# A change to a kernel

A Trainium2 kernel in Tile. Each change is traced through the code before it is run; then its result is given, and at the end why.

## The inputs

From the reference program:

~~~python
D_MODEL = 4096
BATCH = 1
SEQ = 256
DEPTH = 1
MIX_WIDTH = D_MODEL
CONV_WIDTH_CH = MIX_WIDTH // 2
ATTN_HEADS = 16
HEAD_DIM = 128
ATTN_WIDTH = ATTN_HEADS * HEAD_DIM
CONV_KERNEL = 31
DILATED_PATTERNS = ((128, 1), (512, 4), (2048, 16))
ATTN_BLOCK = 128
REL_BUCKETS = 32
REL_MAX_DISTANCE = 1024
NORM_EPS = 1e-6
LN_EPS = 1e-5
NEG_INF = -1e30
IN_SPLITS = (CONV_WIDTH_CH, CONV_WIDTH_CH, CONV_WIDTH_CH,
             ATTN_WIDTH, ATTN_WIDTH, ATTN_WIDTH, ATTN_WIDTH)
IN_WIDTH = sum(IN_SPLITS)
kernel_name = "hybrid_conformer_conv_dilated_window_attn_encoder"
_drawn_inputs = setup_inputs
def setup_inputs(seed: int = 0) -> dict:
    key = jax.random.key(seed)
    ks = jax.random.split(key, 12)
    f32 = jnp.float32
    x = jax.random.normal(ks[0], (BATCH, SEQ, D_MODEL), f32)
    norm_g = 1.0 + 0.02 * jax.random.normal(ks[1], (DEPTH, D_MODEL), f32)
    w_in = jax.random.normal(ks[2], (DEPTH, D_MODEL, IN_WIDTH), f32) * D_MODEL ** -0.5
    q_norm_g = 1.0 + 0.02 * jax.random.normal(ks[3], (DEPTH, HEAD_DIM), f32)
    k_norm_g = 1.0 + 0.02 * jax.random.normal(ks[4], (DEPTH, HEAD_DIM), f32)
    rel_bias = 0.5 * jax.random.normal(ks[5], (REL_BUCKETS, ATTN_HEADS), f32)
    conv_w = jax.random.normal(ks[6], (DEPTH, CONV_KERNEL, CONV_WIDTH_CH), f32) * CONV_KERNEL ** -0.5
    conv_b = 0.02 * jax.random.normal(ks[7], (DEPTH, CONV_WIDTH_CH), f32)
    conv_ln_g = 1.0 + 0.02 * jax.random.normal(ks[8], (DEPTH, CONV_WIDTH_CH), f32)
    conv_ln_b = 0.02 * jax.random.normal(ks[9], (DEPTH, CONV_WIDTH_CH), f32)
    w_out = jax.random.normal(ks[10], (DEPTH, MIX_WIDTH, D_MODEL), f32) * MIX_WIDTH ** -0.5
    return {"x": x, "norm_g": norm_g, "w_in": w_in, "q_norm_g": q_norm_g, "k_norm_g": k_norm_g,
            "rel_bias": rel_bias, "conv_w": conv_w, "conv_b": conv_b, "conv_ln_g": conv_ln_g,
            "conv_ln_b": conv_ln_b, "w_out": w_out}
def setup_inputs(seed=0):
    import zlib
    import numpy as np
    out = dict(_drawn_inputs(seed))
    spreads = {}
    factors = {'norm_g': 7.086,
     'q_norm_g': 8.0,
     'k_norm_g': 8.0,
     'conv_b': 5.978,
     'conv_ln_g': 8.0,
     'conv_ln_b': 8.0}
    for name, (base, spread) in spreads.items():
        noise = np.random.default_rng([zlib.crc32(name.encode()), seed]).standard_normal(out[name].shape)
        drawn = base * np.exp(spread * noise) if base else spread * noise
        out[name] = __import__('jax').numpy.asarray(drawn.astype(out[name].dtype))
    for name, factor in factors.items():
        out[name] = (out[name] * factor).astype(out[name].dtype)
    return out
~~~

## The kernel

This version passes the check below. Parts that the changes do not touch are left out, as marked.

~~~python
import math
from collections import deque
from contextlib import ExitStack
import numpy as np
import concourse.bass as bass
import concourse.tile as tile
from concourse import mybir
from concourse._compat import with_exitstack
F32 = mybir.dt.float32
F32R = mybir.dt.float32r
AF = mybir.ActivationFunctionType
ALU = mybir.AluOpType
AX = mybir.AxisListType
P = 128
S = 256
D = 4096
KT = D // P
NH = 16
DH = 128
CW = 2048
TAPS = 31
MID = TAPS // 2
NORM_EPS = 1e-6
LN_EPS = 1e-5
SCALE = DH ** -0.5
NEG = -1e30
RB = 32
NDEL = 2 * S
PRODUCT = 227
FILL, SAVED = ((0.97, 0.85), (1.0, 0.97)), (700, 1500)
RAW = 3
LANDING = 8500
QUEUED = 2000
SETTLED = 3000
CP_MIN = 900
C4 = 16
X_LOAD = {0: 12, 1: 16, 3: 20, 5: 24, 6: 28}
X_SQUARE = {4: 4, 5: 0, 6: 8, 7: 12, 8: 16, 9: 20, 10: 24, 11: 28}
N_SPLIT, N_WAIT = 10, 3
EVAC_TABLE = {"conv": AF.Sigmoid, "agv": AF.Silu, "gate": AF.Silu}
C_VAL, C_GLU, C_GATE, C_Q, C_K, C_V, C_AG = (2048 * i for i in range(7))
GROUPS = [("conv", cb, C_GLU + 512 * cb, C_VAL + 512 * cb) for cb in range(4)]
# ... lines 43 to 48 left out
N_IN = len(GROUPS)
GROUPS += [("out", og, 1024 * og, 1024 * og + 512) for og in range(4)]
FUSED_IN = range(1, 9)
SUMS = (2, 4, 6, 8, 10, 12, 13)
FUSED = [SUMS if g in FUSED_IN else () for g in range(N_IN)]
# ... lines 54 to 57 left out
ORDERS = N_IN * [range(16)]
ORDERS += [(8, 9, 10, 11, 12, 13, 14, 0, 15, 1, 4, 2, 5, 3, 6, 7)]
ORDERS += 3 * [(8, 9, 0, 10, 1, 11, 2, 12, 3, 13, 4, 14, 5, 6, 15, 7)]
W_SLOTS, W_MORE = 4, 4
VECS = {"conv_b": 0, "ln_g": 16, "ln_b": 32, "q_g": 48, "k_g": 49}
def _relative():
    bucket, pattern = np.zeros(NDEL, np.int64), np.zeros(NDEL, np.float32)
    half, exact, dmax = RB // 2, RB // 4, 1024
    for m in range(NDEL):
# ... lines 67 to 70 left out
        else:
# ... lines 72 to 75 left out
            )
            b = min(b, half - 1)
        b += half if d > 0 else 0
        bucket[m] = b
# ... lines 80 to 82 left out
NONE, ONE, TWO = ((0, 0),), ((1, 0),), ((0, 2), (1, 0))
class Lane:
    def __init__(self, width, engines=(0, 1)):
        self.gens = deque()
        self.width = width
        self.engines = engines
    def add(self, gen):
        self.gens.append(gen)
    def step(self, left, spend):
        spent = 0
        for gen in list(self.gens)[: self.width]:
            if any(left[i] <= 0 for i in self.engines):
                break
            try:
                cost = next(gen) or 0
            except StopIteration:
                self.gens.remove(gen)
                continue
            cost = cost if isinstance(cost, tuple) else (cost, 0)
            spend(*cost)
# ... lines 103 to 115 left out
):
    nc = tc.nc
    xs = x[0].rearrange("(s p) d -> p s d", p=P)
    state = {"side": "side", "taps": True, "held": 0}
    const = ctx.enter_context(tc.tile_pool(name="const", bufs=1))
    sb = ctx.enter_context(tc.tile_pool(name="sb", bufs=1))
    ps = ctx.enter_context(tc.tile_pool(name="ps", bufs=1, space=bass.MemoryType.PSUM))
    def t4(name):
        return sb.tile([P, 4, 256], F32, tag="c4", bufs=C4, name=name)
    def t2(name):
        return sb.tile([P, 512], F32, tag="t2", bufs=5, name=name)
    def h2(name):
        return t2(name).rearrange("p (a b) -> p a b", a=2)
    def side(name):
        state["held"] += 1
        return ps.tile([P, 512], F32, tag=state["side"], bufs=4, name=name)
    ones = const.tile([P, P], F32, name="ones")
    nc.vector.memset(ones, 1.0 / CW)
    def rsqrt(src, shape, mul, eps, name, wait=True):
        n = int(np.prod(shape[1:]))
        tag, bufs = ("rs_small", 6) if n <= 32 else ("rs_big", 5)
        width = [P, S + 2] if tag == "rs_big" else shape
        v, r, t = (
            sb.tile(width, F32, tag=tag, bufs=bufs, name=name + i)[:, : shape[1]] for i in "vrt"
        )
        cost = 160 + n
        nc.vector.tensor_scalar(v, src, mul, eps, op0=ALU.mult, op1=ALU.add)
        yield cost
        if wait:
            yield from settled()
        nc.scalar.activation(r, v, AF.Sqrt)
        yield 0, 1400 + n
        if wait:
            yield from settled()
        nc.vector.reciprocal(r, r)
        nc.vector.tensor_mul(t, r, r)
        yield 3 * cost
        nc.vector.tensor_mul(t, t, v)
        nc.vector.tensor_scalar(t, t, -0.5, 1.5, op0=ALU.mult, op1=ALU.add)
        nc.vector.tensor_mul(r, r, t)
        yield 3 * cost
        return r
    warm = const.tile([P, 1], F32, name="warm")
    first_x = const.tile([P, KT + S], F32, name="first_x")
    g_cols = first_x[:, 0:KT]
    vec_cols = const.tile([P, 50], F32, name="vec_cols")
    def col(nm, i=0):
        return vec_cols[:, VECS[nm] + i : VECS[nm] + i + 1]
    n_pairs = KT // 2
    groups, n_in = GROUPS, N_IN
    NG = len(groups)
    left, now = [0, 0], [0]
    def spend(dve, act=0):
        left[0] -= dve
        left[1] -= act
    def landing(more=0):
        end = now[0] + LANDING + more
        while now[0] < end:
            yield
    def settled():
        end = now[0] + SETTLED
        while now[0] < end:
            yield
    def credit(ns):
        for i in range(2):
            left[i] += FILL[state["taps"]][i] * ns
        now[0] += ns
    raw_tiles = {}
    def load_pair(j, cuts=(0, 2048), between=None):
        g, jj = divmod(j, n_pairs)
        if g >= NG:
            return
        jj = ORDERS[g][jj]
        if groups[g][0] == "out":
            jj = (jj + n_pairs // 2) % n_pairs
        rt = sb.tile([P, 2048], F32, tag="raw", bufs=RAW, name=f"raw{j}")
# ... lines 192 to 197 left out
    def new_pair(j, nm):
        return [
            sb.tile([P, 2, S], F32R, tag=f"x{part}", bufs=n_pairs, name=f"{nm}{part}{j}")
            for part in "hl"
        ]
    raw_pairs = {}
    xT = {}
    def load_xT(k0, n, queue, tile_=None, at=0):
        t = t4(f"xT{k0}") if tile_ is None else tile_
        queue.dma_start(
            t[:, at : at + n, :].rearrange("p a b -> p (a b)"),
            x_cols[:, KT + S * k0 : KT + S * (k0 + n)],
        )
        for i in range(n):
            xT[k0 + i] = t[:, at + i, :]
        return t
    x_tiles = {}
    def sum_squares():
        total = t4("squares")
        for i, k0 in enumerate(X_SQUARE.values()):
            t = t4(f"sq{k0}") if i else total
            if k0:
                nc.scalar.activation(t, x_tiles[k0], AF.Square)
            else:
                nc.scalar.activation(t[:, 0, :], xT[0], AF.Square)
                nc.scalar.activation(t[:, 1:, :], x_tiles[0][:, :3, :], AF.Square)
            spend(0, 1055)
            yield
            if i:
                nc.vector.tensor_add(total, total, t)
                spend(1225)
        total = flat(total)
# ... lines 230 to 235 left out
    def split_x(k):
        j, i = divmod(k, 2)
        if j not in raw_pairs:
            raw_pairs[j] = new_pair(j, "x")
        h, l = (t[:, i, :] for t in raw_pairs[j])
        src = xT[k]
        nc.scalar.activation(h, src, AF.Copy, scale=g_cols[:, k : k + 1])
        nc.vector.scalar_tensor_tensor(
            l, src, g_cols[:, k : k + 1], h.bitcast(F32), op0=ALU.mult, op1=ALU.subtract
        )
        xh[k], xl[k] = h, l
        spend(480, 500)
# ... lines 248 to 273 left out
    def both(j):
        k0 = 2 * j // 4 * 4
        return x_tiles[k0][:, 2 * j - k0 : 2 * j - k0 + 2, :] if k0 else None
    split_gens = deque()
    def split_more(forced=False):
        for gen in list(split_gens)[: 2 if forced else N_SPLIT]:
            if left[0] <= 0 and not forced:
                break
            cost = next(gen, None)
            if cost is None:
                split_gens.remove(gen)
            else:
                spend(*(cost if isinstance(cost, tuple) else (cost,)))
    def x_sums(j):
        yield from block_sums(
            j, src_of=xT, parts=(xnh, xnl), out=xsum, name="xs", small=j in SUMS[5:]
        )
    def block_sums(j, src_of, parts, out, name, small=False):
        a11, a21, a12, a22 = (by_block(src_of[2 * j + k])[:, s] for k in range(2) for s in range(2))
        t = t2(f"{name}_{j}")
        s1, s2, s3, s4 = (
            t[:, P * i : P * i + P].rearrange("p (a i) -> p a i", a=4) for i in range(4)
        )
        nc.vector.tensor_sub(s1, a21, a22)
        nc.vector.tensor_sub(s2, s1, a11)
        yield 580
        nc.vector.tensor_sub(s3, a11, a21)
        nc.vector.tensor_add(s4, a12, s2)
        yield 580
        if small:
            both = [sb.tile([P, 512], F32R, tag="toep", bufs=4, name=f"{name}p{j}{i}") for i in "hl"]
        else:
            both = sb.tile([P, 2, 512], F32R, tag="c4", bufs=C4, name=f"{name}p{j}")
            both = both[:, 0], both[:, 1]
        nc.scalar.copy(both[0], t)
        yield 0, 620
        nc.vector.tensor_sub(both[1], t, both[0].bitcast(F32))
        names = {f"s{i + 1}": [b[:, P * i : P * i + P] for b in both] for i in range(4)}
        names["a11"] = [m[2 * j][:, :P] for m in parts]
        names["a12"] = [m[2 * j + 1][:, :P] for m in parts]
        names["a22"] = [m[2 * j + 1][:, P:] for m in parts]
        out[j] = names
        yield 690
    def by_block(ap):
        if len(ap.shape) == 3:
            return ap.rearrange("p t (s a i) -> p (t s) a i", s=2, a=4)
        return ap.rearrange("p (s a i) -> p s a i", s=2, a=4) if len(ap.shape) == 2 else ap
    def finish_rstd(total):
        pm = side("rms")
        nc.tensor.matmul(pm[:, :S], ones, total, start=True, stop=True)
        for i in range(2):
            nc.tensor.matmul(
                pm[:, S + i : S + i + 1], total[:, P * i : P * i + P], ones[:, 0:1],
                start=True, stop=True,
            )
        yield
        steps = rsqrt(pm[:, : S + 2], [P, S + 2], CW / D, NORM_EPS, "rx", wait=False)
        cost = next(steps)
        state["held"] -= 1
        yield cost
        r = yield from steps
        state["rstd_row"] = r[:, :S]
        state["rstd"] = [r[:, S + i : S + i + 1] for i in range(2)]
    gqk = const.tile([P, 1], F32, name="gqk")
    wT = const.tile([P, 16, TAPS], F32, name="wT")
    bias_dram = tc.dram_tile([NH, NDEL], F32, name="bias_dram")
    def setup_gen():
        for _ in range(8):
            yield
        nc.sync.dma_start(vec_cols, vecs)
        nc.sync.dma_start(wT.rearrange("p a b -> p (a b)"), conv_w)
        for _ in range(4):
            yield
        nc.vector.tensor_mul(gqk, col("q_g"), col("k_g"))
        yield
        tb = t4("tb").rearrange("p a b -> p (a b)")[0:NH, :]
        nc.sync.dma_start(tb, bias_rows)
        for _ in range(4):
            yield
        nc.vector.tensor_add(tb[:, :NDEL], tb[:, :NDEL], tb[:, NDEL:])
        nc.sync.dma_start(bias_dram, tb[:, :NDEL])
        yield 600
    def woven(ap):
        return ap.rearrange("p (a b) -> p b a", a=2)
    def twice(ap):
        return bass.AP(tensor=ap.tensor, offset=ap.offset, ap=[ap.ap[0], [0, 2], *ap.ap[1:]])
    aT, cT, mixA = {}, {}, {}
    conv_ready = {}
    def to_dram(srcs, n, name):
        ds = []
        for i, src in enumerate(srcs):
            ds.append(tc.dram_tile([P, 4 * n], F32, name=f"{name}d{i}"))
            nc.gpsimd.dma_start(ds[i], src)
        return ds
    def from_dram(ds, dsts, n):
        for d, dst in zip(ds, dsts):
            for b in range(4):
                nc.gpsimd.dma_start(
                    dst[32 * b : 32 * b + 32, :].rearrange("p (a n) -> p a n", a=4),
                    bass.AP(
                        tensor=d.tensor,
                        offset=d.offset + b * n,
                        ap=[[4 * n, 32], [P * n, 4], [1, n]],
                    ),
                )
    def through_dram(srcs, dsts, n, name, more=QUEUED):
        ds = to_dram(srcs, n, name)
        yield from landing(more - QUEUED)
        from_dram(ds, dsts, n)
        yield from landing(more)
    def flat(tile_):
        return tile_.rearrange("p a b -> p (a b)")
    def turn_blocks(tiles, name):
        out = []
        for i, tile_ in enumerate(tiles):
            tmp = flat(t4(f"{name}{i}"))
            view = tmp.rearrange("p (b t s i) -> p s t b i", b=4, t=4, s=2)
            for s in range(2):
                nc.vector.transpose(
                    view[:, s],
                    flat(tile_)[:, 512 * s : 512 * s + 512].rearrange(
                        "p (t b x) -> p t b x", t=4, b=4
                    ),
                )
                yield 700
            out.append(tmp)
        return out
    def turn_far(tiles, name):
        tmps = yield from turn_blocks(tiles, name)
        yield from through_dram(tmps, [flat(t) for t in tiles], 256, name)
    def near(far, name, **scale):
        t = t4(name)
        nc.scalar.activation(
            t.rearrange("p t (s a i) -> p (t s) a i", s=2, a=4),
            flat(far).rearrange("p (a t s i) -> p (t s) a i", a=4, t=4, s=2),
            AF.Copy, **scale,
        )
        return t
    def far_view(tile_):
        return flat(tile_).rearrange("p (a t s i) -> p (t s) a i", a=4, t=4, s=2)
    def turned(tile_):
        v = far_view(tile_)
        return [v[:, 2 * t : 2 * t + 2] for t in range(4)]
    a_dram = {}
    def glu_post(cb, a):
        yield
        tmps = yield from turn_blocks([a], f"turn_a{cb}")
        a_dram[cb] = to_dram(tmps, 256, f"turn_a{cb}")
        yield from landing()
        conv_ready[cb] = True
    def fetch_gen(cb):
        while cb not in conv_ready:
            yield
        far = t4(f"far_a{cb}")
        from_dram(a_dram[cb], [flat(far)], 256)
        yield from landing()
        aT[cb] = near(far, f"a{cb}")
        yield 0, 1150
    taps, made = deque(), deque()
    cps = deque((const.tile([P, 4, S], F32, name=f"cp{i}"), 0) for i in range(2))
    def conv_range(k):
        return k - MID, max(0, MID - k), min(S, S + MID - k)
    def conv_products(cb):
        while cb not in cT:
            yield
        a = aT[cb]
        while taps and taps[-1][0] == cb:
            if not cps or cps[0][1] > now[0]:
                yield
                continue
            _, k = taps.pop()
            cp, _ = cps.popleft()
            sh, lo, hi = conv_range(k)
            for t in range(4):
                nc.scalar.activation(
                    cp[:, t, lo:hi], a[:, t, lo + sh : hi + sh], AF.Copy,
                    scale=wT[:, 4 * cb + t, k : k + 1],
                )
                if t == 3:
                    made.append((k, cp, now[0] + SETTLED))
                if t % 2:
                    yield 0, 1020
    conv = {"n": 0, "until": 0}
    def add_by_transfer():
        if state["taps"] or not made or max(made[0][2], conv["until"]) > now[0]:
            return
        k, cp, _ = made.popleft()
        _, lo, hi = conv_range(k)
        nc.gpsimd.dma_start(conv["sum"][:, :, lo:hi], cp[:, :, lo:hi], accum_op=ALU.add)
        conv["until"] = now[0] + LANDING + QUEUED
        cps.append((cp, conv["until"]))
        conv["n"] -= 1
    conv_first = {}
    def center_gen(cb):
        while cb not in aT:
# ... lines 469 to 481 left out
    def conv_gen(cb):
        while cb not in conv_first:
            yield
        a = aT[cb]
        cT[cb] = c = conv["sum"] = conv_first[cb]
        order = sorted((k for k in range(TAPS) if k != MID), key=lambda k: abs(k - MID))
        taps.extend((cb, k) for k in order)
        conv["n"] = len(order)
        while conv["n"] or conv["until"] > now[0]:
            if left[0] <= 0 or conv["until"] > now[0]:
                yield
            elif state["taps"] and made and made[0][2] <= now[0]:
                k, cp, _ = made.popleft()
                _, lo, hi = conv_range(k)
                nc.vector.tensor_add(c[:, :, lo:hi], c[:, :, lo:hi], cp[:, :, lo:hi])
                cps.append((cp, now[0] + SETTLED))
                conv["n"] -= 1
                yield 1225
            elif taps and left[0] > (0 if state["taps"] else 400):
                _, k = taps.popleft()
                sh, lo, hi = conv_range(k)
                conv["n"] -= 1
                for t in range(4):
                    nc.vector.scalar_tensor_tensor(
                        c[:, t, lo:hi], a[:, t, lo + sh : hi + sh],
                        wT[:, 4 * cb + t, k : k + 1], c[:, t, lo:hi],
                        op0=ALU.mult, op1=ALU.add,
                    )
                    yield 470
            else:
                yield
            if conv["n"] == 6 and cb < 3 and cb + 1 not in fetched:
                fetched.add(cb + 1)
                fetch_lane.add(fetch_gen(cb + 1))
        conv_done[cb] = True
    fetched = set()
    conv_done = {}
    def bcast4(ap):
        return bass.AP(tensor=ap.tensor, offset=ap.offset, ap=[ap.ap[0], [0, 4], [1, S]])
    def channel_mean(srcs, name, tot=None):
        tot = t4(name + "tot") if tot is None else tot
        for i, src in enumerate(srcs[1:]):
            nc.vector.tensor_add(tot, srcs[0] if i == 0 else tot, src)
            yield 1220
        flat = tot.rearrange("p a b -> p (a b)")
        for n in (512, 256):
            nc.vector.tensor_add(flat[:, :n], flat[:, :n], flat[:, n : 2 * n])
            yield 160 + n
        tot = flat[:, :S]
        yield from settled()
        while not state["side"]:
            yield
        pm = side(name + "pm")
        nc.tensor.matmul(pm[:, :S], ones, tot, start=True, stop=True)
        yield
        return pm
    ln_done = {}
    def ln_gen():
        while 3 not in conv_done:
            yield
        pm = yield from channel_mean([cT[cb] for cb in range(4)], "mu")
        mu = sb.tile([P, S + 2], F32, tag="rs_big", bufs=5, name="mu")[:, :S]
        nc.scalar.copy(mu, pm[:, :S])
        state["held"] -= 1
        yield 0, 400
        yield from settled()
        for cb in range(4):
            nc.vector.tensor_sub(cT[cb], cT[cb], bcast4(mu))
            yield 1220
        yield from settled()
        sq = [t4(f"sq{cb}") for cb in range(4)]
        for cb in range(4):
            while left[1] <= 0:
                yield
            nc.scalar.activation(sq[cb], cT[cb], AF.Square)
            yield 0, 1050
        yield from settled()
        pv = yield from channel_mean(sq, "va", sq[0])
        steps = rsqrt(pv[:, :S], [P, S], 1.0, LN_EPS, "rc")
        cost = next(steps)
        state["held"] -= 1
        yield cost
        r = yield from steps
        for cb in range(4):
            nc.vector.tensor_mul(cT[cb], cT[cb], bcast4(r))
            yield 1220
        yield from settled()
        for cb in range(4):
            for t in range(4):
                ch = 4 * cb + t
                while left[1] <= 0:
                    yield
                nc.scalar.activation(
                    cT[cb][:, t, :], cT[cb][:, t, :], AF.Silu,
                    bias=col("ln_b", ch), scale=col("ln_g", ch),
                )
                yield 0, 600
            ln_done[cb] = True
    mix_ready, mix_pairs = {}, {}
    g_dram = {}
    def gate_post(cb, g):
        yield
        tmps = yield from turn_blocks([g], f"turn_g{cb}")
        g_dram[cb] = to_dram(tmps, 256, f"turn_g{cb}")
    def gated_gen():
        while 3 not in conv_done:
            yield
        for cb in range(4):
            g = t4(f"far_g{cb}")
            from_dram(g_dram[cb], [flat(g)], 256)
            yield from landing()
            while cb not in ln_done:
                yield
            c = by_block(cT[cb])
            nc.vector.tensor_mul(c, c, far_view(g))
            for t in range(4):
                mix_ready[NH + 4 * cb + t] = c[:, 2 * t : 2 * t + 2]
            for j in range(2):
                mix_pairs[NH // 2 + 2 * cb + j] = c[:, 4 * j : 4 * j + 4]
            yield 1225
    def ag_post(hg, ag):
        yield
        yield from turn_far([ag], f"turn_ag{hg}")
        mixA[hg] = ag
    vt, qt, kt = {}, {}, {}
    qk_ready = {}
    def qk_norm(hg):
        st = sb.tile([P, 16], F32, tag="rs_small", bufs=6, name=f"ssqk{hg}")
        both = (qt[hg], kt[hg])
        for i, src in enumerate(both):
            v = src.rearrange("p a b -> p (a b)")
            for n in range(8):
                while left[1] <= 0:
                    yield
                junk = sb.tile([P, DH], F32, tag="junk", bufs=1, name=f"sq{hg}_{i}_{n}")
                nc.scalar.activation(
                    junk, v[:, DH * n : DH * n + DH], AF.Square,
                    accum_out=st[:, 8 * i + n : 8 * i + n + 1],
                )
                if n % 2:
                    yield 0, 980
        yield from settled()
        r = yield from rsqrt(st, [P, 16], 1.0 / DH, NORM_EPS, f"rqk{hg}")
        yield from settled()
        for i, src in enumerate(both):
            v = src.rearrange("p a b -> p (a b)")
            for n in range(8):
                while left[1] <= 0:
                    yield
                w_ = v[:, DH * n : DH * n + DH]
                nc.scalar.activation(
                    w_, w_, AF.Copy, scale=r[:, 8 * i + n : 8 * i + n + 1]
                )
                if n % 2:
                    yield 0, 800
        yield from settled()
        yield from turn_far([qt[hg], kt[hg]], f"turn_qk{hg}")
        qt[hg] = near(qt[hg], f"near_q{hg}", scale=gqk)
        yield 0, 1150
        qk_ready[hg] = True
    def head_gen(hg, hh):
        h = 4 * hg + hh
        hs = slice(DH * hh, DH * hh + DH)
        while hg not in qk_ready:
            yield
        T = sb.tile([P, 512], F32, tag="toep", bufs=4, name=f"T{h}")
        nc.sync.dma_start(
            T[:, :384],
            bass.AP(
                tensor=bias_dram.tensor,
                offset=bias_dram.offset + h * NDEL + 1,
                ap=[[1, P], [1, 384]],
            ),
        )
        yield from landing()
        while not state["side"]:
            yield
        psc = side(f"psc{h}").rearrange("p (i j) -> p i j", i=2)
        for it in range(2):
            nc.tensor.matmul(
                psc[:, it, :], qt[hg][:, hh, P * it : P * it + P], turned(kt[hg])[hh],
                start=True, stop=True,
            )
        yield
        pr = t2(f"pr{h}")
        pi = pr.rearrange("p (i j) -> p i j", i=2)
        window = bass.AP(
            tensor=T.tensor, offset=T.offset + S - 1, ap=[T.ap[0], [P, 2], [-1, 256]]
        )
        nc.vector.scalar_tensor_tensor(pi, psc, SCALE, window, op0=ALU.mult, op1=ALU.add)
        state["held"] -= 1
        nm = sb.tile([P, 2], F32, tag="st", bufs=8, name=f"nm{h}")
        z = sb.tile([P, 2], F32, tag="st", bufs=8, name=f"z{h}")
        nc.vector.reduce_max(nm, pi, axis=AX.X, negate=True)
        yield 1370
        yield from settled()
        for it in range(2):
            nc.scalar.activation(
                pi[:, it, :], pi[:, it, :], AF.Exp,
                bias=nm[:, it : it + 1], accum_out=z[:, it : it + 1],
            )
        yield 0, 1380
        yield from settled()
        nc.vector.reciprocal(z, z)
        yield 160
        yield from settled()
        for it in range(2):
            nc.scalar.activation(
                pi[:, it, :], pi[:, it, :], AF.Copy, scale=z[:, it : it + 1]
            )
        yield 0, 1000
        yield from settled()
        tmp = T
        nc.vector.transpose(
            tmp.rearrange("p (b c i) -> p c b i", b=4, c=4),
            pr.rearrange("p (c b x) -> p c b x", c=4, b=4),
        )
        yield 700
        yield from through_dram([tmp], [pr], 128, f"turn_p{h}", 3 * QUEUED)
        pT = pr.rearrange("p (a i j x) -> p j i a x", a=4, i=2, j=2)
        while hg not in mixA or not state["side"]:
            yield
        po = side(f"po{h}")
        for jt in range(2):
            nc.tensor.matmul(
                po[:, :S], vt[hg][:, jt, hs], pT[:, jt], start=jt == 0, stop=jt == 1
            )
        yield
        m = turned(mixA[hg])[hh]
        nc.vector.tensor_mul(m, m, by_block(po[:, :S]))
        state["held"] -= 1
        mix_ready[h] = m
        mix_pairs[h // 2] = far_view(mixA[hg])[:, hh // 2 * 4 : hh // 2 * 4 + 4]
        yield 415
    mh, ml = {}, {}
    progress = {"in": -1}
    mx = {}
    def mix_split_gen():
        waiting, later, done = list(ORDERS[N_IN]), [], 0
        while waiting or later:
            ready = [j for j in waiting if 2 * j in mix_ready and 2 * j + 1 in mix_ready]
            if not ready or progress["in"] < done + 3:
                if later:
                    j = later.pop(0)
                    yield from block_sums(j, src_of=mix_ready, parts=(mh, ml), out=mx, name="ms")
                else:
                    yield
                continue
            j = ready[0]
            waiting.remove(j)
            done += 2
            h, l = new_pair(j, "m")
            nc.scalar.copy(by_block(h), mix_pairs[j])
            yield 0, 620
            nc.vector.tensor_sub(by_block(l), mix_pairs[j], by_block(h).bitcast(F32))
            for i in range(2):
                mh[2 * j + i], ml[2 * j + i] = h[:, i, :], l[:, i, :]
            yield 690
            if j in FUSED[N_IN]:
                yield from block_sums(j, src_of=mix_ready, parts=(mh, ml), out=mx, name="ms")
            elif j in FUSED[-1]:
                later.append(j)
    post_lane, head_lane, gate_lane, mix_lane = Lane(2, (0,)), Lane(4), Lane(1, ()), Lane(1)
    fetch_lane, ag_lane = Lane(1, (1,)), Lane(1, ())
    conv_lane, ln_lane, cp_lane = Lane(1, ()), Lane(1, (0,)), Lane(1, (1,))
    center_lane = Lane(1, (1,))
    post_lane.add(setup_gen())
    fetch_lane.add(fetch_gen(0))
    for cb in range(4):
        conv_lane.add(conv_gen(cb))
        center_lane.add(center_gen(cb))
        cp_lane.add(conv_products(cb))
    ln_lane.add(ln_gen())
    gate_lane.add(gated_gen())
    mix_lane.add(mix_split_gen())
    lanes = (
        gate_lane, fetch_lane, center_lane, ag_lane, post_lane, head_lane, ln_lane, ln_lane, post_lane,
        mix_lane, mix_lane,
    )
    def pump(more=0):
        credit(more)
        if left[0] > 0:
            split_more()
        for lane in lanes:
            lane.step(left, spend)
        add_by_transfer()
        for _ in range(0 if split_gens else 8):
            if not conv_lane.step(left, spend):
                break
        for _ in range(2):
            if left[1] > CP_MIN and state["taps"] and not split_gens:
                cp_lane.step(left, spend)
        for i in range(2):
            left[i] = min(left[i], SAVED[i])
    def more_rows():
        if split_gens:
            split_more(True)
        else:
            pump(PRODUCT)
    def busy():
        return head_lane.gens or gate_lane.gens
    xr_tiles = {}
    def add_out(g, e, s, acc, queues=(nc.sync,)):
        c, n = groups[g][2 + e], 512 // len(queues)
        for i, queue in enumerate(queues):
            t = xr_tiles[(g, e)][:, s, n * i : n * i + n]
            nc.vector.tensor_add(t, t, acc[:, n * i : n * i + n])
            spend(690 // len(queues))
            queue.dma_start(y[0][P * s : P * s + P, c + n * i : c + n * i + n], t)
    def half_tile(g, e):
        kind, idx = groups[g][:2]
        tile_ = t4(f"{kind}{idx}_{e}")
        flat = tile_.rearrange("p a b -> p (a b)")
        return tile_, flat.rearrange("p (s c) -> p s c", s=2)
    def evacuate(g, e, accs):
        rstd = state["rstd"]
        if e == 1:
            pair, tile_ = state["sig"]
        else:
            tile_, pair = half_tile(g, e)
            state["sig"] = pair, tile_
        for s in range(2):
            t = pair[:, s, :]
            if e == 0:
                nc.scalar.activation(t, accs[s], AF.Sigmoid, scale=rstd[s])
            else:
                nc.vector.scalar_tensor_tensor(t, accs[s], rstd[s], t, op0=ALU.mult, op1=ALU.mult)
                spend(745)
        spend(0, 690)
        post(g, e, tile_, pair)
    def evacuate_sum(g, e, s, acc):
        kind = groups[g][0]
        fn = EVAC_TABLE.get(kind, AF.Copy) if e == 0 or kind == "gate" else AF.Copy
        fused = (g, e) in more_tiles
        if not fused and s == 0:
# ... lines 817 to 835 left out
    def post(g, e, tile_, pair):
        kind, idx = groups[g][:2]
        if kind == "conv" and e == 1:
            post_lane.add(glu_post(idx, tile_))
        elif kind == "gate":
            post_lane.add(gate_post(2 * idx + e, tile_))
        elif kind == "agv" and e == 0:
            ag_lane.add(ag_post(idx, tile_))
        elif kind == "agv":
            vt[idx] = pair
        elif kind == "qk" and e == 0:
            qt[idx] = tile_
        elif kind == "qk":
            kt[idx] = tile_
            post_lane.add(qk_norm(idx))
            for hh in range(4):
                head_lane.add(head_gen(idx, hh))
    more_tiles = {}
    accs = {}
    def products(n, e, part):
        g, k = divmod(n, KT)
        if k == 0 and part == 0:
            accs[(g, e)] = [
                ps.tile([P, 512], F32, tag="acc", bufs=4, name=f"acc{g}_{e}_{s}") for s in range(2)
            ]
        h, l = xh[k], xl[k]
        key = divmod(n, 2)
        wp = woven(stream.parts[key][part][:, 512 * e : 512 * e + 512])
        for s in range(2):
            a = accs[(g, e)][s]
            hs, ls = h[:, P * s : P * s + P], l[:, P * s : P * s + P]
            if part == 0:
                nc.tensor.matmul(a, hs, wp, start=k == 0, stop=False)
                nc.tensor.matmul(a, ls, wp, start=False, stop=False)
            else:
                nc.tensor.matmul(a, hs, wp, start=False, stop=k == KT - 1)
        credit(PRODUCT * (4 - 2 * part))
        if part == 1:
            if k == KT - 1:
                evacuate(g, e, accs.pop((g, e)))
            if e == 1:
                del stream.parts[key]
                stream.free(key)
    class Stream:
        def __init__(self):
            self.held = {"ws": 0, "c4": 0}
            self.tags = {}
            self.more = 0
# ... lines 884 to 893 left out
        def room(self, n, more):
            held = self.held
            return held["ws"] + n <= W_SLOTS and held["c4"] + more <= self.more
        def tile(self, name, of, tag):
            self.held[tag] += 1
            self.tags.setdefault(of, []).append(tag)
            bufs, n = (W_SLOTS, 2048) if tag == "ws" else (C4, 1024)
            return sb.tile([P, n], F32R, tag=tag, bufs=bufs, name=name)
        def two(self, name, of):
            if self.room(0, 2):
                return [self.tile(f"{name}{i}", of, "c4") for i in range(2)]
            t = self.tile(name, of, "ws")
            return t[:, :1024], t[:, 1024:]
        def free(self, of):
            for tag in self.tags.pop(of):
                self.held[tag] -= 1
        def step(self):
            if not self.todo or not any(self.room(*need) for need in self.todo[0][0]):
                return False
            _, f, u = self.todo.popleft()
            f()
            self.parts_left[u] -= 1
            if not self.parts_left[u]:
                del raw_tiles[u]
                load_pair(u + RAW)
            return True
        def split_one(self, u):
            def part(k):
                src = raw_tiles[u][:, k]
                h, l = self.two(f"wh{u}_{k}", (u, k))
                nc.scalar.copy(h, src)
                nc.vector.tensor_sub(l, src, h.bitcast(F32))
                spend(1225, 1055)
                self.parts[(u, k)] = (h, l)
            def first():
                src = raw_tiles[0][:, 0]
                h, l = self.two("wh0_0", (0, 0))
                a, b = slice(0, 512), slice(512, 1024)
                nc.vector.tensor_copy(h[:, a], src[:, a])
                split_x(0)
                nc.scalar.copy(h[:, b], src[:, b])
                for c in (a, b):
                    nc.vector.tensor_sub(l[:, c], src[:, c], h[:, c].bitcast(F32))
                self.parts[(0, 0)] = (h, l)
            return [(TWO, first if u + k == 0 else lambda k=k: part(k)) for k in range(2)]
        def split_plain(self, u):
            def first():
                self.parts[(u, "h")] = self.tile(f"wh{u}", (u, "h"), "ws")
                high(0)
            def high(k):
                h = self.parts[(u, "h")][:, 1024 * k : 1024 * k + 1024]
                nc.scalar.copy(h, raw_tiles[u][:, k])
                spend(0, 1055)
            def low():
                h, l = self.parts[(u, "h")], self.tile(f"wl{u}", (u, "l"), "ws")
                src = raw_tiles[u].rearrange("p k c -> p (k c)")
                nc.vector.tensor_sub(l, src, h.bitcast(F32))
                spend(2290)
                self.parts[(u, "l")] = l
            return [(ONE, first), (NONE, lambda: high(1)), (ONE, low)]
        def split_fused(self, u):
            def blocks():
                return raw_tiles[u].rearrange("p k (e c) -> p (k e) c", e=2)
            def both(name, src, names):
                hl = self.two(f"{name}_{u}", (u, name))
                h, l = (t.rearrange("p (a c) -> p a c", a=2) for t in hl)
                nc.scalar.copy(h, src)
                nc.vector.tensor_sub(l, src, h.bitcast(F32))
                spend(1225, 1055)
                for i, nm in enumerate(names):
                    self.parts[(u, nm)] = (h[:, i, :], l[:, i, :])
            def one():
                r = blocks()
                both("b", r[:, 0:2, :], ("b11", "b21"))
                nc.vector.tensor_add(r[:, 0:4:3, :], r[:, 0:3:2, :], twice(r[:, 3, :]))
                spend(1225)
            def two():
                r = blocks()
                t = self.tile(f"b22_{u}", (u, "b22"), "c4" if self.room(0, 1) else "ws")
# ... lines 973 to 982 left out
            def three():
                both("t13", blocks()[:, 0:4:3, :], ("t1", "t3"))
            def four():
                both("t42", blocks()[:, 1:3, :], ("t4", "t2"))
            return [(TWO, one), (((0, 1), (1, 0)), two), (TWO, three), (TWO, four)]
        def bank(self, g, name, tag):
            return ps.tile([P, 512], F32, tag=tag, bufs=4, name=f"{name}_{g}")
        def triple(self, acc, a, b, start, stop):
            h, l = (woven(part) for part in b)
            nc.tensor.matmul(acc, a[0], h, start=start, stop=False)
            nc.tensor.matmul(acc, a[1], h, start=False, stop=False)
            nc.tensor.matmul(acc, a[0], l, start=False, stop=stop)
            credit(3 * PRODUCT)
        def add(self):
            return next(self.adding, None)
        def before(self):
            while self.step():
                pass
# ... lines 1001 to 1095 left out
        def blocks_of(self, u, j, rows, part):
            w = self.parts[(u, part)]
            for k in range(2):
                a = [rows[i][2 * j + k] for i in range(2)]
                yield (
                    [[t[:, P * s : P * s + P] for t in a] for s in range(2)],
                    [
                        woven(w[:, 1024 * k + 512 * e : 1024 * k + 512 * e + 512])
                        for e in range(2)
                    ],
                )
# ... lines 1107 to 1124 left out
        def plain_last(self, u, j, rows, s, e, one):
            acc = one[f"c{s + 1}{e + 1}"]
            for part in "hl":
                for k, (a, b) in enumerate(self.blocks_of(u, j, rows, part)):
                    end = part == "l" and k == 1
                    nc.tensor.matmul(acc, a[s][0], b[e], start=False, stop=end)
                    if part == "h":
                        nc.tensor.matmul(acc, a[s][1], b[e], start=False, stop=False)
            credit(6 * PRODUCT)
# ... lines 1134 to 1231 left out
    mix_lane.engines = ()
    for g in range(n_in, NG):
        stream.group(g)
def _layout(i):
    def cols(a):
        return a.reshape(-1, P).T
# ... lines 1238 to 1253 left out
    return {
# ... lines 1255 to 1259 left out
        "bias_rows": np.concatenate(
            [i["rel_bias"].T[:, bucket], np.tile(pattern, (NH, 1))], axis=1
        ),
    }
_OUT = ((1, S, D), "float32")
def kernel(**inputs):
# ... lines 1266 to 1270 left out
    for name, a in feed.items():
        a = np.ascontiguousarray(a)
        arrays[f"in_{name}_dram"] = a
        args.append(
            nc.dram_tensor(
# ... lines 1276 to 1278 left out
    args.append(
        nc.dram_tensor(
# ... lines 1281 to 1288 left out
~~~

## The check

Each version is built for the chip and then run in the instruction-level simulator with its race detector on. The run must end, and the outputs must be finite and agree with the reference within bounds. A version can fail by a data race, a semaphore race, a deadlock, NaN or inf, wrong values, a read of memory that it has not written, or a refusal by the build. The simulator fills memory that was never written with NaN and refuses most reads of bytes that still belong to an earlier tile. Tile gives a tile its slot at its first write; tiles of one tag take their slots in the order in which the code first writes them, while other ready work may be reordered; a deadlock over slots is found when the kernel is built.

## Change 1, to the kernel above

~~~diff
--- before.py
+++ after.py
@@ -176,6 +176,9 @@
         end = now[0] + SETTLED
         while now[0] < end:
             yield
+    def engine(i):
+        while left[i] <= 0:
+            yield
     def credit(ns):
         for i in range(2):
             left[i] += FILL[state["taps"]][i] * ns
@@ -344,7 +347,9 @@
         nc.sync.dma_start(wT.rearrange("p a b -> p (a b)"), conv_w)
         for _ in range(4):
             yield
-        nc.vector.tensor_mul(gqk, col("q_g"), col("k_g"))
+        nc.vector.scalar_tensor_tensor(
+            gqk, col("q_g"), SCALE, col("k_g"), op0=ALU.mult, op1=ALU.mult
+        )
         yield
         tb = t4("tb").rearrange("p a b -> p (a b)")[0:NH, :]
         nc.sync.dma_start(tb, bias_rows)
@@ -402,7 +407,7 @@
         tmps = yield from turn_blocks(tiles, name)
         yield from through_dram(tmps, [flat(t) for t in tiles], 256, name)
     def near(far, name, **scale):
-        t = t4(name)
+        t = sb.tile([P, 4, 256], scale.pop("dtype", F32), tag="c4", bufs=C4, name=name)
         nc.scalar.activation(
             t.rearrange("p t (s a i) -> p (t s) a i", s=2, a=4),
             flat(far).rearrange("p (a t s i) -> p (t s) a i", a=4, t=4, s=2),
@@ -533,7 +538,7 @@
             yield
         pm = side(name + "pm")
         nc.tensor.matmul(pm[:, :S], ones, tot, start=True, stop=True)
-        yield
+        yield from settled()
         return pm
     ln_done = {}
     def ln_gen():
@@ -549,19 +554,26 @@
             nc.vector.tensor_sub(cT[cb], cT[cb], bcast4(mu))
             yield 1220
         yield from settled()
-        sq = [t4(f"sq{cb}") for cb in range(4)]
+        total = None
         for cb in range(4):
             while left[1] <= 0:
                 yield
-            nc.scalar.activation(sq[cb], cT[cb], AF.Square)
+            sq = t4(f"sq{cb}")
+            nc.scalar.activation(sq, cT[cb], AF.Square)
             yield 0, 1050
-        yield from settled()
-        pv = yield from channel_mean(sq, "va", sq[0])
+            if not total:
+                total = sq
+                continue
+            yield from settled()
+            nc.vector.tensor_add(total, total, sq)
+            yield 1225
+        pv = yield from channel_mean([total], "va", total)
         steps = rsqrt(pv[:, :S], [P, S], 1.0, LN_EPS, "rc")
         cost = next(steps)
         state["held"] -= 1
         yield cost
         r = yield from steps
+        state["far_g"] = True
         for cb in range(4):
             nc.vector.tensor_mul(cT[cb], cT[cb], bcast4(r))
             yield 1220
@@ -584,16 +596,25 @@
         tmps = yield from turn_blocks([g], f"turn_g{cb}")
         g_dram[cb] = to_dram(tmps, 256, f"turn_g{cb}")
     def gated_gen():
-        while 3 not in conv_done:
-            yield
+        while "far_g" not in state:
+            yield
+        far = {}
+        def fetch(cb):
+            if cb < 4:
+                far[cb] = t4(f"far_g{cb}"), now[0] + LANDING
+                from_dram(g_dram[cb], [flat(far[cb][0])], 256)
+        fetch(0)
+        yield
+        fetch(1)
         for cb in range(4):
-            g = t4(f"far_g{cb}")
-            from_dram(g_dram[cb], [flat(g)], 256)
-            yield from landing()
+            g, landed = far.pop(cb)
+            while now[0] < landed:
+                yield
             while cb not in ln_done:
                 yield
             c = by_block(cT[cb])
             nc.vector.tensor_mul(c, c, far_view(g))
+            fetch(cb + 2)
             for t in range(4):
                 mix_ready[NH + 4 * cb + t] = c[:, 2 * t : 2 * t + 2]
             for j in range(2):
@@ -604,6 +625,7 @@
         yield from turn_far([ag], f"turn_ag{hg}")
         mixA[hg] = ag
     vt, qt, kt = {}, {}, {}
+    qh, ql, kh, kl, vh, vl = {}, {}, {}, {}, {}, {}
     qk_ready = {}
     def qk_norm(hg):
         st = sb.tile([P, 16], F32, tag="rs_small", bufs=6, name=f"ssqk{hg}")
@@ -636,9 +658,30 @@
                     yield 0, 800
         yield from settled()
         yield from turn_far([qt[hg], kt[hg]], f"turn_qk{hg}")
-        qt[hg] = near(qt[hg], f"near_q{hg}", scale=gqk)
-        yield 0, 1150
+        kh[hg] = near(kt[hg], f"kh{hg}", dtype=F32R)
+        nc.vector.tensor_scalar(flat(qt[hg]), flat(qt[hg]), gqk, None, op0=ALU.mult)
+        yield 690, 1150
+        yield from settled()
+        qh[hg] = near(qt[hg], f"qh{hg}", dtype=F32R)
+        kl[hg] = sb.tile([P, 4, 256], F32R, tag="c4", bufs=C4, name=f"kl{hg}")
+        nc.vector.tensor_sub(by_block(kl[hg]), far_view(kt[hg]), by_block(kh[hg]).bitcast(F32))
+        yield 1225, 1150
+        yield from settled()
+        ql[hg] = sb.tile([P, 4, 256], F32R, tag="c4", bufs=C4, name=f"ql{hg}")
+        nc.vector.tensor_sub(by_block(ql[hg]), far_view(qt[hg]), by_block(qh[hg]).bitcast(F32))
+        yield 1225
         qk_ready[hg] = True
+    def split_v(hg):
+        yield
+        h = sb.tile([P, 2, 512], F32R, tag="c4", bufs=C4, name=f"vh{hg}")
+        nc.scalar.copy(h, vt[hg])
+        yield 0, 1055
+        yield from settled()
+        yield from engine(0)
+        l = sb.tile([P, 2, 512], F32R, tag="c4", bufs=C4, name=f"vl{hg}")
+        nc.vector.tensor_sub(l, vt.pop(hg), h.bitcast(F32))
+        vh[hg], vl[hg] = h, l
+        yield 1225
     def head_gen(hg, hh):
         h = 4 * hg + hh
         hs = slice(DH * hh, DH * hh + DH)
@@ -658,39 +701,50 @@
             yield
         psc = side(f"psc{h}").rearrange("p (i j) -> p i j", i=2)
         for it in range(2):
-            nc.tensor.matmul(
-                psc[:, it, :], qt[hg][:, hh, P * it : P * it + P], turned(kt[hg])[hh],
-                start=True, stop=True,
-            )
+            a = [q[hg][:, hh, P * it : P * it + P] for q in (qh, ql)]
+            b = [woven(k[hg][:, hh, :]) for k in (kh, kl)]
+            nc.tensor.matmul(psc[:, it, :], a[0], b[0], start=True, stop=False)
+            nc.tensor.matmul(psc[:, it, :], a[1], b[0], start=False, stop=False)
+            nc.tensor.matmul(psc[:, it, :], a[0], b[1], start=False, stop=True)
         yield
+        yield from engine(0)
         pr = t2(f"pr{h}")
         pi = pr.rearrange("p (i j) -> p i j", i=2)
-        window = bass.AP(
-            tensor=T.tensor, offset=T.offset + S - 1, ap=[T.ap[0], [P, 2], [-1, 256]]
-        )
-        nc.vector.scalar_tensor_tensor(pi, psc, SCALE, window, op0=ALU.mult, op1=ALU.add)
-        state["held"] -= 1
         nm = sb.tile([P, 2], F32, tag="st", bufs=8, name=f"nm{h}")
         z = sb.tile([P, 2], F32, tag="st", bufs=8, name=f"z{h}")
-        nc.vector.reduce_max(nm, pi, axis=AX.X, negate=True)
-        yield 1370
-        yield from settled()
+        for it in range(2):
+            nc.vector.tensor_tensor_reduce(
+                pi[:, it, :].rearrange("p (s t) -> p t s", s=2),
+                psc[:, it, :].rearrange("p (t s) -> p t s", s=2),
+                bass.AP(
+                    tensor=T.tensor, offset=T.offset + S - 1 + P * it,
+                    ap=[T.ap[0], [-1, P], [-P, 2]],
+                ),
+                -1.0, 3e38, ALU.add, ALU.min, nm[:, it : it + 1],
+            )
+        state["held"] -= 1
+        yield 960
+        yield from settled()
+        yield from engine(1)
         for it in range(2):
             nc.scalar.activation(
                 pi[:, it, :], pi[:, it, :], AF.Exp,
-                bias=nm[:, it : it + 1], accum_out=z[:, it : it + 1],
+                bias=nm[:, it : it + 1], scale=-1.0, accum_out=z[:, it : it + 1],
             )
         yield 0, 1380
         yield from settled()
+        yield from engine(0)
         nc.vector.reciprocal(z, z)
         yield 160
         yield from settled()
+        yield from engine(1)
         for it in range(2):
             nc.scalar.activation(
                 pi[:, it, :], pi[:, it, :], AF.Copy, scale=z[:, it : it + 1]
             )
         yield 0, 1000
         yield from settled()
+        yield from engine(0)
         tmp = T
         nc.vector.transpose(
             tmp.rearrange("p (b c i) -> p c b i", b=4, c=4),
@@ -698,17 +752,28 @@
         )
         yield 700
         yield from through_dram([tmp], [pr], 128, f"turn_p{h}", 3 * QUEUED)
-        pT = pr.rearrange("p (a i j x) -> p j i a x", a=4, i=2, j=2)
-        while hg not in mixA or not state["side"]:
+        yield from engine(1)
+        ph = sb.tile([P, 512], F32R, tag="toep", bufs=4, name=f"ph{h}")
+        nc.scalar.copy(ph, pr)
+        yield 0, 620
+        yield from settled()
+        yield from engine(0)
+        pl = sb.tile([P, 512], F32R, tag="t2", bufs=5, name=f"pl{h}")
+        nc.vector.tensor_sub(pl, pr, ph.bitcast(F32))
+        yield 690
+        while hg not in mixA or hg not in vh or not state["side"]:
             yield
         po = side(f"po{h}")
         for jt in range(2):
-            nc.tensor.matmul(
-                po[:, :S], vt[hg][:, jt, hs], pT[:, jt], start=jt == 0, stop=jt == 1
-            )
+            a = [v[hg][:, jt, hs] for v in (vh, vl)]
+            b = [p.rearrange("p (a i j x) -> p j a x i", a=4, i=2, j=2)[:, jt] for p in (ph, pl)]
+            nc.tensor.matmul(po[:, :S], a[0], b[0], start=jt == 0, stop=False)
+            nc.tensor.matmul(po[:, :S], a[1], b[0], start=False, stop=False)
+            nc.tensor.matmul(po[:, :S], a[0], b[1], start=False, stop=jt == 1)
         yield
+        yield from engine(0)
         m = turned(mixA[hg])[hh]
-        nc.vector.tensor_mul(m, m, by_block(po[:, :S]))
+        nc.vector.tensor_mul(m, m, po[:, :S].rearrange("p (a x i) -> p i a x", a=4, i=2))
         state["held"] -= 1
         mix_ready[h] = m
         mix_pairs[h // 2] = far_view(mixA[hg])[:, hh // 2 * 4 : hh // 2 * 4 + 4]
@@ -741,10 +806,10 @@
                 yield from block_sums(j, src_of=mix_ready, parts=(mh, ml), out=mx, name="ms")
             elif j in FUSED[-1]:
                 later.append(j)
-    post_lane, head_lane, gate_lane, mix_lane = Lane(2, (0,)), Lane(4), Lane(1, ()), Lane(1)
+    post_lane, head_lane, gate_lane, mix_lane = Lane(2, (0,)), Lane(4, ()), Lane(1, ()), Lane(1)
     fetch_lane, ag_lane = Lane(1, (1,)), Lane(1, ())
     conv_lane, ln_lane, cp_lane = Lane(1, ()), Lane(1, (0,)), Lane(1, (1,))
-    center_lane = Lane(1, (1,))
+    center_lane, v_lane = Lane(1, (1,)), Lane(1, ())
     post_lane.add(setup_gen())
     fetch_lane.add(fetch_gen(0))
     for cb in range(4):
@@ -755,7 +820,7 @@
     gate_lane.add(gated_gen())
     mix_lane.add(mix_split_gen())
     lanes = (
-        gate_lane, fetch_lane, center_lane, ag_lane, post_lane, head_lane, ln_lane, ln_lane, post_lane,
+        gate_lane, fetch_lane, center_lane, ag_lane, v_lane, post_lane, head_lane, *4 * (ln_lane,), post_lane,
         mix_lane, mix_lane,
     )
     def pump(more=0):
@@ -843,6 +908,7 @@
             ag_lane.add(ag_post(idx, tile_))
         elif kind == "agv":
             vt[idx] = pair
+            v_lane.add(split_v(idx))
         elif kind == "qk" and e == 0:
             qt[idx] = tile_
         elif kind == "qk":
~~~

### Trace

1. The hunks in order.
- `engine(i)`: a trace-time gate on `left[i]`; it emits no instruction.
- `gqk` becomes `q_g * SCALE * k_g`.
- `near` takes a dtype; tag `c4`, 16 slots.
- `channel_mean` waits `settled()` after its matmul into a `side` bank.
- `ln_gen` adds the squares into `total` one at a time; sets `state["far_g"]`.
- `gated_gen` fetches two `far_g` tiles (`c4`) ahead.
- `qk_norm` adds `kh`, `qh`, `kl`, `ql` (F32R, `c4`); `split_v` adds `vh`, `vl` (`c4`).
- `head_gen`: three score matmuls per `it` into `psc`; `tensor_tensor_reduce` into `pr`, `nm`; Exp with `scale=-1.0`; `ph` (`toep`, 4), `pl` (`t2`, 5); six matmuls into `po`.
- `head_lane` becomes `Lane(4, ())`; `v_lane` is new; `ln_lane` steps four times.

2. `if not total:`. At cb=0 `total` is None and takes `sq0`. At cb=1 to 3 the test asks the truth value of a tile handle; the Trainium skill does not say how a handle answers. With a true handle, `total` = sq0+sq1+sq2+sq3. `channel_mean([total], "va", total)` has an empty `srcs[1:]`, folds 1024 to 512 to 256 columns, and `ones` = 1/2048 gives the mean over 128 × 4 × 4 = 2048 channels. The variance is unchanged.

3. `gated_gen`. `fetch(0)`, `fetch(1)`, then `fetch(2)` after cb=0, `fetch(3)` after cb=1; `fetch(4)` and `fetch(5)` are stopped by `if cb < 4`. Every `far.pop(cb)` finds its entry. `far_g` is set after `3 in conv_done`, so the start is later than before. The multiply still stands behind `while cb not in ln_done`.

4. Scale. SCALE moved from the score instruction into `gqk`, applied once by `tensor_scalar(flat(qt[hg]), ..., gqk, ...)`. After `turn_far` the partition is the head dimension, as the old `near(..., scale=gqk)` on the same tile assumed. `gqk` is written in `setup_gen`, first in `post_lane`. `kl = far_view(kt) - by_block(kh)`: `near` writes order `(t s) a i`, and `by_block` on a 3-D tile reads that same view, shape [P, 8, 4, 32]. The low parts match the high parts element by element.

5. Score layout. `woven` is `p (a b) -> p b a`, a=2: key n = 128a + b streams at column 2b + a. The reduce reads `psc` as `(t s)`, so t=b, s=a, key 128s + t. It writes `pi` as `(s t) -> t s`, column 128s + t: natural order. Window address: 255 + 128·it − t − 128s, equal to the old 255 + 128·it − j. Range: it=0 gives 255 down to 0, it=1 gives 383 down to 128, inside the 384 loaded columns.

6. Sign. With −1.0 as a scale on the sum and 3e38 as the seed of `min`, `pi` = −(score + bias) and `nm` = −max. Exp computes exp(−pi + nm) = exp(x − max), at most 1. A masked −1e30 becomes +1e30, then exp(−1e30) = 0. The argument order of this builder is not stated in the Trainium skill; the arithmetic closes under this reading. One input is in PSUM, one in SBUF, which VectorE allows.

7. Written bits. The Trainium skill, page "PSUM — Partial Sum Buffer", states that a `first_mm` matmul clears the bits of the whole bank but not the data. `psc` it=1 starts after it=0 issued its `stop=True`, and matmuls complete in program order, so columns 0:256 keep their finished sums. `po` has one group: `start=jt == 0` on the first matmul only. Columns stream as `a x i`, and the reader `(a x i) -> p i a x` gives [P, 2, 4, 32], matching `turned(mixA[hg])[hh]`.

8. Slots of `t2`, 5 for `head_lane` width 4. Each head now holds `pr` and asks for `pl` while `pr` is live: `tensor_sub(pl, pr, ...)` reads one and first-writes the other. Can it close a cycle? Heads A to D hold four `pr`. `plA` takes slot 5, `prA` is released by that same subtract, `plB` takes it, and so on; at the end four `pl` are live and one slot is free. A new `prE` exists only after A's generator ends, when `plA` has its readers issued. The heads alone never need a sixth slot. Another user, `block_sums`, holds `t` across yields: its last read `tensor_sub(both[1], t, ...)` comes two yields after the first write. If `plA` is written while four `pr` and `t` are live, `plA` waits for a release that comes from a later VectorE instruction. Tile may reorder other ready work, so that subtract can go first if its `both` tile has a slot. Possible trouble, not certain.

9. Slots of `toep`, 4. `T` is last read by the DMA in `to_dram`, issued before `ph` is written. Each head holds at most one of `T`, `ph` at a time, so four heads need four. `block_sums(small=True)` takes two more at a moment set in lines that are left out. Previously `T` freed early; now `ph` holds the slot until the `po` matmuls, which stand behind `hg in mixA` and `hg in vh`. A new `T` comes only after a head ends, so head order closes this.

10. Slots of `c4`, 16. Per head group the live set was near-q, `kt`, `vt`, `mixA`: 4. Now it is `qh`, `ql`, `kh`, `kl`, `vh`, `vl`, `mixA`: 7. Inside `qk_norm` the peak is `qt`, `kt`, `kh`, `qh`, `kl`: 5, then `kt` frees before `ql`. Also live: four `cT`, an `aT`, the `xsum` tiles for the five large `SUMS` during `FUSED_IN`, and up to `self.more` stream tiles. One group: 7 + 4 + 5 = 16 if all overlap, with more from a second group. `ln_gen` drops from four squares to two, and `far_g` is delayed until the squares are gone, then holds two. The group order and the setting of `more` are in lines left out (43 to 48, `__init__`, `group`), so the true peak cannot be formed.

11. Space and banks. No tag or `bufs` grows; `ph` and `pl` are 2048 bytes like their tags. `side` stays at 4 for four heads plus `ln_gen`; `pm` is now held 3000 longer. `state["held"] -= 1` still pairs with each `side` that the change touches.

12. Operands. F32R tiles are written by ScalarE copies and VectorE subtracts and read back through `.bitcast(F32)`; both matmul operands are F32R from SBUF, and the outputs are 256 fp32 columns. `vt.pop(hg)` is safe because `head_gen` no longer reads `vt`. All ordering is by Tile on named tiles; `T` is read through its own tensor and offset.

13. Weighing. Indices, signs and accumulation flags close in steps 4 to 7. No fault is certain on every schedule. First among the possible ones is a slot deadlock at build, on `c4` (step 10) or `t2` (step 8); second a refusal of `tensor_tensor_reduce` with 3-D views. The riskiest new access is `tensor_sub(pl, pr, ph.bitcast(F32))`, closed by `Lane(4, ())` against `bufs=5`. The forecast is a pass, by a narrow margin over deadlock.

Verdict before the run: it passes the check (chance of passing: 55 in 100).

### Result

The version deadlocked.

~~~text
DeadlockException: Deadlock detected!
Tile pl12_9893 (needed by I-9894, InstTensorTensor from kernel.py::762) is waiting for a slot of tag 't2' of pool 'sb' (bufs=5); all of that tag's slots are held by ms_3_9882, pr12_9366, pr13_9382, pr14_9387, pr15_9414.
Tile raw231_9922 (needed by I-9923, InstDMACopy from kernel.py::197) is waiting for a slot of tag 'raw' of pool 'sb' (bufs=3); all of that tag's slots are held by raw228_9770, raw229_9818, raw230_9867.
If the tiles on a line above must be live at the same time, raise bufs= for their tag or give some of them another tag.
  line 1350, in kernel: with tile.TileContext(nc) as tc, tc.manual_schedule():
~~~

## Trying a fix

Step 8 found this fault. `pl12` is the fifth head request, `pr12` to `pr15` fill four of the five `t2` slots, and `ms_3` is the `t` of an open `block_sums`. Its releasing subtract is traced after `pl12`. The `raw231` line likely follows. No `pl` may be written during an open sum.

~~~diff
--- before.py
+++ after.py
@@ -117,5 +117,5 @@
     nc = tc.nc
     xs = x[0].rearrange("(s p) d -> p s d", p=P)
-    state = {"side": "side", "taps": True, "held": 0}
+    state = {"side": "side", "taps": True, "held": 0, "sums": 0}
     const = ctx.enter_context(tc.tile_pool(name="const", bufs=1))
     sb = ctx.enter_context(tc.tile_pool(name="sb", bufs=1))
@@ -294,4 +294,5 @@
     def block_sums(j, src_of, parts, out, name, small=False):
         a11, a21, a12, a22 = (by_block(src_of[2 * j + k])[:, s] for k in range(2) for s in range(2))
+        state["sums"] += 1
         t = t2(f"{name}_{j}")
         s1, s2, s3, s4 = (
@@ -312,4 +313,5 @@
         yield 0, 620
         nc.vector.tensor_sub(both[1], t, both[0].bitcast(F32))
+        state["sums"] -= 1
         names = {f"s{i + 1}": [b[:, P * i : P * i + P] for b in both] for i in range(4)}
         names["a11"] = [m[2 * j][:, :P] for m in parts]
@@ -759,4 +761,6 @@
         yield from settled()
         yield from engine(0)
+        while state["sums"]:
+            yield
         pl = sb.tile([P, 512], F32R, tag="t2", bufs=5, name=f"pl{h}")
         nc.vector.tensor_sub(pl, pr, ph.bitcast(F32))
~~~

Four heads hold at most four `t2` slots between steps. Between heads and sums, the fifth now serves either one open sum or one `pl`, whose subtract frees its `pr` at once. The open sum finishes in its own lane and never waits for a head. No tile grows. Waiting heads keep `ph` and their `c4` operands longer and shift the traced order, so a deadlock over `c4`, or a fault hidden behind this one, such as a refusal, remains possible. A pass is more likely. Chance of passing: 72 in 100.

The patched version passed the check.

The pass, in the simulator and not on a chip, confirms that keeping `pl` out of an open sum removes the deadlock; it does not show that this margin is the smallest. The patch cures the fault. It gives up the overlap of a sum with a head's `pl` step, even with a slot free. The forecast's "in its own lane" holds for the `ms` sums; where `x_sums` is stepped is in left-out lines. That the fifth slot serves only one open sum or one `pl` also rests on left-out lines, which may hold other users of `t2`.

## Why change 1 failed

Tiles that are live together need as many slots as there are tiles, and where the written order of an engine stands, a release written later on that engine cannot supply one. The second half comes from the message's `tc.manual_schedule()`, under which the written order likely stands, and from VectorE's queue, which is strictly FIFO. Before the change heads had no `pl`, so four `pr` and one `t` fitted.

On a chip. The build stops while the instructions are being ordered, so no program exists and nothing reaches a chip.

The trace in hindsight. Step 8 named the exact set: "If `plA` is written while four `pr` and `t` are live". It then discounted it as "Possible trouble, not certain", on the ground that "Tile may reorder other ready work, so that subtract can go first". It did not check that a later VectorE subtract could be moved ahead of the blocked one; the message shows this did not happen. Step 8 also miscounted the life of `t`: the last read comes three yields after the first write, not two. Step 10 gave "7 + 4 + 5 = 16 if all overlap" and left out the `aT` that it had just listed, which makes 17. Step 13 still listed `t2` as possible, yet called this very access closed: "closed by `Lane(4, ())` against `bufs=5`" counts heads only and leaves out `t`. The printed code showed that the overlap was possible: `pump` steps `head_lane` and `mix_lane` in turn, and `t` lives across `yield 580`, `yield 580` and `yield 0, 620`. Six tiles against five slots should have put a deadlock ahead of a pass. Step 13 also listed `c4` ahead of `t2`; the message names no `c4` wait, and the patched version passed with no such deadlock and no refusal of `tensor_tensor_reduce`.

To carry over. When a change adds a tile to a shared tag inside interleaved generators, count the peak over every lane that uses the tag, including source and destination of one instruction. If it exceeds `bufs`, check that the releasing read can run before the write that waits for the slot, rather than trusting reordering. It cannot when it depends on that write, or when it stands behind it in the kept order of the same engine.
